# A change to a kernel

A Trainium2 kernel in raw Bass. Each change is traced through the code before it is run; then its result is given, and at the end why.

## The inputs

From the reference program:

~~~python
D_MODEL = 1024
BATCH = 1
SEQ = 256
DEPTH = 1
POOL_WINDOWS = (2, 4, 8, 16)
POOL_GROUPS = len(POOL_WINDOWS)
POOL_GROUP_W = 128
POOL_W = POOL_GROUPS * POOL_GROUP_W
GDN_HEADS = 8
GDN_DK = 128
GDN_DV = 128
GDN_W = GDN_HEADS * GDN_DK
GDN_CONV = 4
GDN_CHUNK = 64
N_BRANCH = 2
IN_SPLITS = (POOL_W,
             POOL_W + 3 * GDN_W,
             POOL_W + 4 * GDN_W,
             POOL_W + 4 * GDN_W + GDN_HEADS,
             POOL_W + 4 * GDN_W + 2 * GDN_HEADS)
IN_W = POOL_W + 4 * GDN_W + 2 * GDN_HEADS + N_BRANCH * D_MODEL
N_EXPERTS = 32
TOP_K = 4
EXPERT_HIDDEN = D_MODEL
SWIGLU_LIMIT = 7.0
SWIGLU_ALPHA = 1.702
MOE_BLOCK = 128
RMS_EPS = 1e-6
ADA_INIT_SCALE = 0.5
kernel_name = "hybrid_pool_gdn_moe_adaln"
_drawn_inputs = setup_inputs
def setup_inputs(seed: int = 0) -> dict:
    key = jax.random.key(seed)
    ks = jax.random.split(key, 26)
    L, D = DEPTH, D_MODEL
    nrm = lambda k, shape: jax.random.normal(k, shape, jnp.float32)
    fan = lambda k, shape, fan_in: nrm(k, shape) * fan_in ** -0.5
    dt = jnp.exp(jax.random.uniform(ks[11], (L, GDN_HEADS), jnp.float32,
                                    minval=math.log(1e-3), maxval=math.log(1e-1)))
    return {
        "x": nrm(ks[0], (BATCH, SEQ, D)),
        "c": nrm(ks[1], (BATCH, D)),
        "ada_w": fan(ks[2], (L, D, 6 * D), D) * ADA_INIT_SCALE,
        "ada_b": 0.01 * nrm(ks[3], (L, 6 * D)),
        "norm_mix_g": 1.0 + 0.05 * nrm(ks[4], (L, D)),
        "norm_ffn_g": 1.0 + 0.05 * nrm(ks[5], (L, D)),
        "w_in": fan(ks[6], (L, D, IN_W), D),
        "conv_w": fan(ks[7], (L, GDN_CONV, 3 * GDN_W), GDN_CONV),
        "pool_w": fan(ks[8], (L, POOL_GROUPS, POOL_GROUP_W, POOL_GROUP_W), POOL_GROUP_W),
        "pool_scale": 1.0 + 0.05 * nrm(ks[9], (L, POOL_W)),
        "a_log": jnp.log(jax.random.uniform(ks[10], (L, GDN_HEADS), jnp.float32, minval=1.0, maxval=16.0)),
        "dt_bias": dt + jnp.log(-jnp.expm1(-dt)),
        "gdn_norm_g": 1.0 + 0.05 * nrm(ks[12], (L, GDN_DV)),
        "w_pool_out": fan(ks[13], (L, POOL_W, D), POOL_W),
        "w_gdn_out": fan(ks[14], (L, GDN_W, D), GDN_W),
        "w_out": fan(ks[15], (L, D, D), D),
        "router_w": fan(ks[16], (L, D, N_EXPERTS), D),
        "router_b": 0.01 * nrm(ks[17], (L, N_EXPERTS)),
        "exp_w1": fan(ks[18], (L, N_EXPERTS, D, 2 * EXPERT_HIDDEN), D),
        "exp_b1": 0.01 * nrm(ks[19], (L, N_EXPERTS, 2 * EXPERT_HIDDEN)),
        "exp_w2": fan(ks[20], (L, N_EXPERTS, EXPERT_HIDDEN, D), EXPERT_HIDDEN),
        "exp_b2": 0.01 * nrm(ks[21], (L, N_EXPERTS, D)),
        "final_norm_g": 1.0 + 0.05 * nrm(ks[22], (D,)),
    }
def setup_inputs(seed=0):
    import zlib
    import numpy as np
    out = dict(_drawn_inputs(seed))
    spreads = {}
    factors = {'ada_b': 3.364,
     'norm_mix_g': 3.447,
     'pool_scale': 5.152,
     'a_log': 3.572,
     'gdn_norm_g': 7.455,
     'router_b': 49.232,
     'exp_b1': 64.0,
     'exp_b2': 64.0,
     'norm_ffn_g': 8.0}
    for name, (base, spread) in spreads.items():
        noise = np.random.default_rng([zlib.crc32(name.encode()), seed]).standard_normal(out[name].shape)
        drawn = base * np.exp(spread * noise) if base else spread * noise
        out[name] = __import__('jax').numpy.asarray(drawn.astype(out[name].dtype))
    for name, factor in factors.items():
        out[name] = (out[name] * factor).astype(out[name].dtype)
    return out
~~~

## The kernel

This version passes the check below. Parts that the changes do not touch are left out, as marked.

~~~python
from contextlib import ExitStack
import numpy as np
import concourse.bass as bass
from concourse import mybir
F32 = mybir.dt.float32
I32 = mybir.dt.int32
U32 = mybir.dt.uint32
ALU = mybir.AluOpType
ACT = mybir.ActivationFunctionType
AX = mybir.AxisListType
P = 128
D = 1024
S = 256
T = S // P
KC = D // P
HEADS = 8
HG = 4
HALF = P // 2
LEVELS = (2, 4, 8, 16, 32, 64)
WINDOWS = (2, 4, 8, 16)
POOL_W = 512
GDN_W = 1024
TAPS = 4
E = 32
TOPK = 4
SLOTS = 64
MAX_BLOCKS = E + TOPK * S // SLOTS
RING = 6
CW = 512
EPS = 1e-6
LIMIT = 7.0
ALPHA = 1.702
COL_POOL = 0
COL_QKV = POOL_W
COL_Z = COL_QKV + 3 * GDN_W
COL_BA = COL_Z + GDN_W
COL_GATE = COL_BA + 2 * HEADS
ROW_ADA_B = 0
ROW_C = 48
ROW_G1 = 56
ROW_G2 = 64
ROW_POOL = 72
ROW_GDN = 76
ROWS = 77
CONST = {}
# ... lines 46 to 52 left out
CONST_W = _at
# ... lines 54 to 57 left out
    def put(name, a):
        o, w = CONST[name]
        c[:, o:o + w] = a
# ... lines 61 to 81 left out
def program(nc, x, c, ada_w, ada_b, norm_mix_g, norm_ffn_g, w_in, conv_w, pool_w, pool_scale, a_log,
            dt_bias, gdn_norm_g, w_pool_out, w_gdn_out, w_out, router_w, router_b, exp_w1, exp_b1,
            exp_w2, exp_b2, final_norm_g, const, out):
    with ExitStack() as ctx:
        ctx.enter_context(nc.allow_non_contiguous_dma(reason="small parameter rows"))
        def sb(name, shape, dt=F32):
            return ctx.enter_context(nc.sbuf_tensor(name, shape, dt))
        def sem(name):
            return ctx.enter_context(nc.semaphore(name))
        ring = sb("ring", [P, RING, KC, CW])
        consts = sb("consts", [P, CONST_W])
        region_x = sb("region_x", [P, 2048])
        region_h = sb("region_h", [P, 2048])
        qkv = sb("qkv", [P, 24, S])
# ... lines 96 to 98 left out
        cols = sb("cols", [P, ROWS])
        conv_cols = sb("conv_cols", [P, TAPS, 24])
        mod = sb("mod", [P, 48])
        scale1 = sb("scale1", [P, KC])
        scale2 = sb("scale2", [P, KC])
        c_act = sb("c_act", [P, KC])
        rw = sb("rw", [P, KC, E])
        rb = sb("rb", [P, E])
        stat = sb("stat", [P, 2, 4])
# ... lines 108 to 110 left out
        small = sb("small", [P, 48])
        blocks_i = sb("blocks_i", [1, 2 * P + 1], I32)
        def const_tile(name):
            o, w = CONST[name]
            return consts[:, o:o + w]
        ident = const_tile("ident")
        ones = const_tile("ones")
        def over_heads(tile):
            return tile.unsqueeze(1).to_broadcast([P, HG, P])
        def per_head(a):
            return a.unsqueeze(2).to_broadcast([P, HG, P])
        xt = region_x[:, :].rearrange("p (t d) -> p t d", t=T)
        hT = region_h[:, :].rearrange("p (c s) -> p c s", c=KC)
# ... lines 124 to 132 left out
        wba = work[:, 8704:8832].rearrange("p (c n) -> p c n", c=KC)
        rows = work[:, 8832:8960]
        conv_rows = work[:, 8960:9088]
        ada_sum = region_z[:, :, :].rearrange("p (b a h) s -> p b a (h s)", b=2, a=2)
        def matrices(tensor, i):
            return tensor[:, i * 1024:(i + 1) * 1024].rearrange("p (t h n) -> p t h n", t=T, h=HG)
        decay = matrices(region_x, 0)
# ... lines 140 to 152 left out
        def take(n, parts=P):
            nonlocal m
            a = work[0:parts, m:m + n]
            m += n
            return a
# ... lines 158 to 191 left out
        bank = [ctx.enter_context(nc.psum_tensor(f"bank{i}", [P, 512], F32)) for i in range(8)]
        def pair(i):
            return bank[i][:, :].rearrange("p (a s) -> p a s", a=2)
        def quad(i):
            return bank[i][:, :].rearrange("p (h n) -> p h n", h=HG)
        const_in = sem("const_in")
        rows_in = sem("rows_in")
        x_in = sem("x_in")
        early_in = sem("early_in")
        b_in = sem("b_in")
        fin_in = sem("fin_in")
        out_done = sem("out_done")
        landed = [sem(f"landed{i}") for i in range(RING)]
        used = [sem(f"used{i}") for i in range(RING)]
        vec_chain = sem("vec_chain")
        pe_rows = sem("pe_rows")
        vec_cols = sem("vec_cols")
        act_c = sem("act_c")
        act_xsq = sem("act_xsq")
        act_xrms = sem("act_xrms")
        vec_xn = sem("vec_xn")
        pe_xT = sem("pe_xT")
        vec_adastep = sem("vec_adastep")
        vec_ada = sem("vec_ada")
        pe_ada = sem("pe_ada")
        vec_hT = sem("vec_hT")
# ... lines 218 to 322 left out
        vec_out = sem("vec_out")
        def cut(w, lo, n=CW):
            return w[0, :, lo:lo + n].rearrange("(c p) n -> p c n", p=P)
        def slot_as(i, c):
            return ring[:, i, :, :].rearrange("p c n -> p (c n)").rearrange("p (c n) -> p c n", c=c)
        chunks = [("ada", cut(ada_w, CW * i)) for i in range(4)]
        for i in range(6):
            chunks += [("qkv", cut(w_in, COL_QKV + CW * i)), ("ada2", cut(ada_w, CW * (4 + i)))]
        chunks += [("ada2", cut(ada_w, CW * 10)), ("pool", cut(w_in, COL_POOL)), ("ada2", cut(ada_w, CW * 11))]
# ... lines 332 to 334 left out
        chunks += [("gate1", cut(w_in, COL_GATE + D + CW * i)) for i in range(2)]
        chunks += [("gdn_out", cut(w_gdn_out, CW * i)) for i in range(2)]
        chunks += [("w_out", cut(w_out, CW * i)) for i in range(2)]
        chunk_no = {}
        for n, (kind, _) in enumerate(chunks):
            chunk_no.setdefault(kind, []).append(n)
        USES = len(chunks) // RING
# ... lines 342 to 344 left out
        def w_slot(n, j, k):
            return ring[:, n % RING, k, j * P:(j + 1) * P]
        block = ctx.enter_context(nc.Block())
        def further_blocks(eng, body):
            eng.wait_ge(vec_route, 1)
            count = eng.value_load(blocks_i[0:1, 2 * P:2 * P + 1], min_val=E, max_val=MAX_BLOCKS)
            with eng.Fori(1, count) as n:
                body(n)
            return count
        def at_least(eng, sem_, value):
            if not isinstance(value, int) or value > 0:
                eng.wait_ge(sem_, value)
        def expert_of(eng, n):
            return eng.value_load(blocks_i[0:1, bass.ds(n, 1)], min_val=0, max_val=E - 1)
        def start_of(eng, n):
            return eng.value_load(blocks_i[0:1, bass.ds(n + P, 1)], min_val=0, max_val=S - SLOTS)
        @block.sync
        def _(sp):
            sp.dma_start(rows[ROW_C:ROW_C + 8, :], c.rearrange("b (r n) -> (b r) n", n=P)).then_inc(rows_in, 16)
            sp.dma_start(rows[ROW_ADA_B:ROW_ADA_B + 48, :],
                         ada_b.rearrange("l (r n) -> (l r) n", n=P)).then_inc(rows_in, 16)
            sp.dma_start(consts[:, :], const).then_inc(const_in, 16)
            for t in range(T):
                sp.dma_start(xt[:, t, :], x[0, t * P:(t + 1) * P, :]).then_inc(x_in, 16)
            sp.wait_ge(rows_in, 16 * 10)
            for n, (kind, src) in enumerate(chunks):
                if n >= RING:
                    sp.wait_ge(used[n % RING], n // RING)
                dst = slot_as(n % RING, 4) if kind == "pool_out" else ring[:, n % RING, :, :]
                sp.dma_start(dst, src).then_inc(landed[n % RING], 16)
            def stream(n):
                e = 0 if isinstance(n, int) else expert_of(sp, n)
                for s in range(RING):
                    src = w1_dram[e, :, 2 * s:2 * s + 2, :] if s < 4 else w2_dram[e, s - 4]
                    sp.wait_ge(used[s], n + USES)
                    sp.dma_start(slot_as(s, 2), src).then_inc(landed[s], 16)
            stream(0)
            further_blocks(sp, stream)
            for t in range(T):
                sp.wait_ge(vec_out, t + 1)
                sp.dma_start(out[0, t * P:(t + 1) * P, :], fin[:, t, :]).then_inc(out_done, 16)
            sp.wait_ge(out_done, 16 * T)
        @block.gpsimd
        def _(pool):
            pool.dma_start(pw, pool_w[0].rearrange("g p n -> p g n")).then_inc(early_in, 16)
            pool.dma_start(wba, cut(w_in, COL_BA, 2 * HEADS)).then_inc(early_in, 16)
            pool.dma_start(small[:, 0:8], dt_bias[0].partition_broadcast(P)).then_inc(early_in, 16)
            pool.dma_start(small[:, 8:16], a_log[0].partition_broadcast(P)).then_inc(early_in, 16)
            pool.dma_start(rb[:, :], router_b[0].partition_broadcast(P)).then_inc(early_in, 16)
            pool.dma_start(rw[:, :, :], router_w[0].rearrange("(c p) n -> p c n", p=P)).then_inc(early_in, 16)
            for i in range(8):
                pool.wait_ge(act_silu, i + 1)
                src = qkv[:, 2 * i:2 * i + 2, :].rearrange("p a s -> p (a s)")
                nc.gpsimd.tensor_tensor(sq[:, i, :], src, src, ALU.mult).then_inc(pool_sq, 1)
            for g in range(2):
                for t in range(T):
                    b = 2 * g + t
                    pool.wait_ge(act_decay, b + 1)
                    nc.gpsimd.tensor_tensor(decay[:, t], decay[:, t], over_heads(const_tile("strict")), ALU.mult)
                    nc.gpsimd.tensor_tensor(decayT[:, t], decayT[:, t], over_heads(const_tile("causal")),
                                            ALU.mult).then_inc(pool_decay, 1)
                for t in range(T):
                    b = 2 * g + t
                    pool.wait_ge(vec_l, b + 1)
                    nc.gpsimd.tensor_tensor(inv[:, t], decay[:, t], over_heads(const_tile("off1")),
                                            ALU.mult).then_inc(pool_off, 1)
                    pool.wait_ge(vec_lT, b + 1)
                    nc.gpsimd.tensor_tensor(invT[:, t], lT[:, t], over_heads(const_tile("off1T")),
                                            ALU.mult).then_inc(pool_off, 1)
                for i, s in enumerate(LEVELS):
                    for t in range(T):
                        if i:
                            pool.wait_ge(pe_prod, 12 * g + 2 * (i - 1) + t + 1)
                        nc.gpsimd.tensor_tensor(off[:, t], lT[:, t], over_heads(const_tile(f"off{s}T")),
                                                ALU.mult).then_inc(pool_off, 1)
            pool.wait_ge(vec_w, 2)
            for b in range(4):
                pool.wait_ge(vec_o, b + 1)
                nc.gpsimd.tensor_tensor(o_sq[:, b, :], o_flat[:, b, :], o_flat[:, b, :], ALU.mult).then_inc(pool_osq, 1)
            for i in range(2):
                at = slice(i * SLOTS, i * SLOTS + E)
                pool.dma_start(b1_rows[at, :], exp_b1[0][:, i * D:(i + 1) * D]).then_inc(b_in, 16)
                pool.dma_start(b2_rows[at, :], exp_b2[0][:, i * 512:(i + 1) * 512]).then_inc(b_in, 16)
            pool.dma_start(fin_g, final_norm_g.partition_broadcast(P)).then_inc(fin_in, 16)
        @block.scalar
        def _(act):
            for j in range(TAPS):
                act.dma_start(conv_rows[24 * j:24 * j + 24, :],
                              conv_w[0, j, :].rearrange("(r n) -> r n", n=P)).then_inc(rows_in, 16)
            for row, src, n in ((ROW_G1, norm_mix_g, 8), (ROW_G2, norm_ffn_g, 8), (ROW_POOL, pool_scale, 4),
                                (ROW_GDN, gdn_norm_g, 1)):
                act.dma_start(rows[row:row + n, :], src.rearrange("l (r n) -> (l r) n", n=P)).then_inc(rows_in, 16)
            act.wait_ge(vec_cols, 1)
            nc.scalar.activation(c_act[:, :], cols[:, ROW_C:ROW_C + 8], ACT.Silu).then_inc(act_c, 1)
            act.wait_ge(x_in, 16 * T)
            for t in range(T):
                nc.scalar.activation(region_y[:, 4 * t:4 * t + 4, :].rearrange("p c s -> p (c s)"), xt[:, t, :],
                                     ACT.Square, accum_out=stat[:, 0, t:t + 1]).then_inc(act_xsq, 1)
            act.wait_ge(act_xsq, 2)
            act.wait_ge(vec_cols, 2)
            nc.scalar.activation(stat[:, 0, 2:4], stat[:, 0, 0:2], ACT.Sqrt, scale=1.0 / D,
                                 bias=small[:, 16:17]).then_inc(act_xrms, 1)
            for i in range(12):
                act.wait_ge(vec_conv, i + 1)
                a = qkv[:, 2 * i:2 * i + 2, :]
                nc.scalar.activation(a, a, ACT.Silu).then_inc(act_silu, 1)
            act.wait_ge(pe_ba, 1)
            act.wait_ge(vec_ba, 1)
            nc.scalar.activation(heads_in[:, BETA], bank[4][:, 0:32].rearrange("p (t n) -> p t n", t=T)[:, :, 0:8],
                                 ACT.Sigmoid).then_inc(act_ba, 1)
            for i in range(4):
                if i == 2:
                    act.wait_ge(vec_ba, 2)
                    nc.scalar.activation(heads_in[:, EMAG], heads_in[:, MAG], ACT.Exp, scale=-1.0)
                    nc.scalar.activation(small[:, 24:32], small[:, 8:16], ACT.Exp).then_inc(act_ba, 1)
                act.wait_ge(pe_pair, 14 + i + 1)
                nc.scalar.activation(region_y[:, 2 * i:2 * i + 2, :], pair((14 + i) % 4),
                                     ACT.Sigmoid).then_inc(act_pair, 1)
            act.wait_ge(pe_ssq, 1)
            nc.scalar.activation(norms, bank[4][0:2 * HEADS, 0:S], ACT.Sqrt, scale=const_tile("qscale")[0:2 * HEADS, :],
                                 bias=small[0:2 * HEADS, 17:18]).then_inc(act_norm, 1)
            act.wait_ge(vec_g, 2)
            nc.scalar.activation(heads_in[:, EG:KDF + 1], heads_in[:, EG:KDF + 1], ACT.Exp).then_inc(act_ba, 1)
            def z_copy(i):
                act.wait_ge(pe_z, i + 1)
                nc.scalar.activation(region_z[:, 2 * i:2 * i + 2, :], pair(7), ACT.Silu).then_inc(act_z, 1)
            def gate1_copy(i):
                act.wait_ge(pe_gate1, i + 1)
                nc.scalar.activation(gate1[:, 2 * i:2 * i + 2, :], pair(6 + i % 2), ACT.Sigmoid).then_inc(act_gate1, 1)
            for g in range(2):
                for t in range(T):
# ... lines 476 to 481 left out
                for i in range(len(LEVELS)):
                    for t in range(T):
                        act.wait_ge(pe_prod, 12 * g + 2 * i + t + 1)
                        nc.scalar.activation(prod[:, t], quad(3 * t + 1), ACT.Copy).then_inc(act_prod, 1)
                for t in range(T):
                    act.wait_ge(pe_uw, 2 * g + t + 1)
# ... lines 488 to 522 left out
            def gathered(m):
                act.wait_ge(pe_gather, m + 1)
                at_least(act, pe_xturn, m)
                nc.scalar.activation(x_nat, bank[3][:, :], ACT.Copy).then_inc(act_xnat, 1)
            def turned_x(m):
                act.wait_ge(pe_xturn, m + 1)
                nc.scalar.activation(xT.rearrange("p c a s -> p (c a s)"), bank[3][:, :], ACT.Copy).then_inc(act_xT, 1)
            def turned_act(n, b):
                act.wait_ge(pe_actT, 2 * n + b + 1)
                nc.scalar.activation(actT[:, b].rearrange("p c a s -> p (c a s)"), bank[b][:, 0:256],
                                     ACT.Copy).then_inc(act_actT, 1)
            def serve(n):
                for b in range(2):
                    act.wait_ge(vec_glu, 2 * n + b + 1)
                    at_least(act, vec_act, 2 * n + b - 1)
                    nc.scalar.activation(sig[:, b, :], glu[:, b, :], ACT.Sigmoid, scale=ALPHA).then_inc(act_sig, 1)
                gathered(n + 1)
                act.wait_ge(pe_selT, n + 1)
                nc.scalar.activation(wselT, bank[2][:, 0:T * P], ACT.Copy).then_inc(act_selT, 1)
                turned_act(n, 0)
                turned_x(n + 1)
                turned_act(n, 1)
# ... lines 545 to 548 left out
            for i in range(4):
                act.wait_ge(vec_fin, i + 1)
                nc.scalar.activation(fin_sq[:, i // 2, (i % 2) * 512:(i % 2 + 1) * 512],
                                     fin[:, i // 2, (i % 2) * 512:(i % 2 + 1) * 512], ACT.Square,
                                     accum_out=stat[:, 0, i:i + 1]).then_inc(act_fin, 1)
            for t in range(T):
                act.wait_ge(vec_rms, 2 * t + 1)
                nc.scalar.activation(stat[:, 1, t:t + 1], stat[:, 1, t:t + 1], ACT.Sqrt, scale=1.0 / D,
                                     bias=small[:, 16:17]).then_inc(act_rms, 1)
        @block.tensor
        def _(pe):
            def arrived(n):
                pe.wait_ge(landed[n % RING], 16 * (n // RING + 1))
            done_chunk = []
            def free_slot(n):
                done_chunk.append(n)
            def carry(mm):
                if done_chunk:
                    mm.then_inc(used[done_chunk.pop() % RING], 1)
            def project(out_ap, n, j, rhs, kc=KC, w=None):
                for k in range(kc):
                    mm = nc.tensor.matmul(out_ap, w(k) if w else w_slot(n, j, k), rhs[:, k, :],
                                          start=(k == 0), stop=(k == kc - 1))
                    if k == 0:
                        carry(mm)
                return mm
            pe.wait_ge(const_in, 16)
            pe.wait_ge(rows_in, 16 * 10)
            nc.tensor.transpose(bank[6][:, 0:ROWS], rows[0:ROWS, :], ident[0:ROWS, 0:ROWS])
            nc.tensor.transpose(bank[6][:, 128:128 + 96], conv_rows[0:96, :], ident[0:96, 0:96]).then_inc(pe_rows, 1)
            pe.wait_ge(vec_xn, 2)
            for f in range(KC):
                for t in range(T):
                    mm = nc.tensor.transpose(pair(f // 2)[:, f % 2, t * P:(t + 1) * P],
                                             xt[:, t, f * P:(f + 1) * P], ident)
            mm.then_inc(pe_xT, 1)
            def ada_columns(n, out_ap):
                pe.wait_ge(vec_ada, n + 1)
                slot = (chunk_no["ada"] + chunk_no["ada2"])[n] % RING
                for j in range(4):
                    mm = nc.tensor.matmul(out_ap[:, j:j + 1], ada_sum[:, n % 2, 0, j * P:(j + 1) * P],
                                          ones[:, 0:1], start=True, stop=True)
                    if j == 0:
                        mm.then_inc(used[slot], 1)
                mm.then_inc(pe_ada, 1)
            for n in range(4):
                ada_columns(n, bank[5][:, 4 * n:4 * n + 4])
            pe.wait_ge(vec_hT, 1)
            released = {}
            for i in range(12):
                released[i] = (vec_conv, i + 1)
# ... lines 600 to 603 left out
            def pair_of(i, n, j, rhs, kc=KC, w=None):
                if i >= 4:
                    pe.wait_ge(*released[i - 4])
                for a in range(2):
                    mm = project(pair(i % 4)[:, a, :], n, j + a, rhs, kc, w and (lambda k, a=a: w(k, a)))
                mm.then_inc(pe_pair, 1)
                return mm
            def ada2_columns(m):
                ada_columns(4 + m, bank[7][:, 4 * m:4 * m + 4])
            for i in range(12):
                n = chunk_no["qkv"][i // 2]
                arrived(n)
# ... lines 616 to 663 left out
            def pool_out_pair(i):
                pair_of(18 + i, n, 0, y_pool, 4, lambda k, a: wp[:, k, (2 * i + a) * P:(2 * i + a + 1) * P])
# ... lines 666 to 679 left out
            def z_pair(i):
                n = chunk_no["z"][i // 2]
                arrived(n)
                pe.wait_ge(*((act_z, i) if i else (vec_mod2, 1)))
                for a in range(2):
                    mm = project(pair(7)[:, a, :], n, 2 * (i % 2) + a, hT)
                mm.then_inc(pe_z, 1)
                if i % 2:
                    free_slot(n)
            def gate1_pair(i):
                n = chunk_no["gate1"][i // 2]
                arrived(n)
                if i == 1:
                    pe.wait_ge(act_z, 4)
                if i > 1:
                    pe.wait_ge(act_gate1, i - 1)
                for a in range(2):
                    mm = project(pair(6 + i % 2)[:, a, :], n, 2 * (i % 2) + a, hT)
                mm.then_inc(pe_gate1, 1)
                if i % 2:
                    free_slot(n)
# ... lines 701 to 794 left out
            def tail_pair(i, n, b, rhs):
                for a in range(2):
                    mm = project(pair(b)[:, a, :], n, 2 * (i % 2) + a, rhs)
                mm.then_inc(pe_tail, 1)
                if i % 2:
                    free_slot(n)
# ... lines 801 to 860 left out
                mm = nc.tensor.matmul(bank[5][:, t * E:(t + 1) * E], const_tile("before"), mask[:, t, :],
                                      start=True, stop=(t == 0))
# ... lines 863 to 868 left out
            def gather(m):
                pe.wait_ge(vec_sel, m + 1)
                at_least(pe, act_xT, m)
                for t in range(T):
                    for h in range(2):
                        mm = nc.tensor.matmul(bank[3][h * SLOTS:(h + 1) * SLOTS, :], sel[:, t, :],
                                              h2[:, t, h * 512:(h + 1) * 512], start=(t == 0), stop=(t == T - 1))
                mm.then_inc(pe_gather, 1)
            def turn_x(m):
                pe.wait_ge(act_xnat, m + 1)
                for c in range(4):
                    mm = nc.tensor.transpose(bank[3][:, c * P:(c + 1) * P], x_nat[:, c * P:(c + 1) * P], ident)
                mm.then_inc(pe_xturn, 1)
            def turn_act(n, b):
                pe.wait_ge(vec_act, 2 * n + b + 1)
                for c in range(2):
                    mm = nc.tensor.transpose(bank[b][:, c * P:(c + 1) * P], act_nat[:, b, c * P:(c + 1) * P], ident)
                mm.then_inc(pe_actT, 1)
            def bias(n):
                pe.wait_ge(act_xT, n + 1)
                pe.wait_ge(vec_onehot, n + 1)
                for h in range(2):
                    for b in range(2):
                        nc.tensor.matmul(bank[b][h * SLOTS:(h + 1) * SLOTS, :], onehot[b * SLOTS:b * SLOTS + E, :],
                                         b1_rows[b * SLOTS:b * SLOTS + E, h * 512:(h + 1) * 512],
                                         start=True, stop=False)
            def hidden(n, q, i, b):
                c = 2 * q + i
                for h in range(2):
                    lo = b * D + h * 512
                    mm = nc.tensor.matmul(bank[b][h * SLOTS:(h + 1) * SLOTS, :], xT[:, c % 4, c // 4, :],
                                          slot_as(q, 2)[:, i, lo:lo + 512], start=False, stop=(c == KC - 1))
                return mm
# ... lines 902 to 915 left out
            def w2_chunk(n, b):
                pe.wait_ge(act_actT, 2 * n + b + 1)
                pe.wait_ge(landed[4 + b], 16 * (n + USES + 1))
                for h in range(2):
                    for c in range(2):
                        for o in range(2):
                            lo = c * D + o * 512
                            mm = nc.tensor.matmul(bank[2][o * SLOTS:(o + 1) * SLOTS, :], actT[:, b, c, h, :],
                                                  slot_as(4 + b, 2)[:, h, lo:lo + 512],
                                                  start=(b + h + c == 0), stop=(b + h + c == 3))
                mm.then_inc(used[4 + b], 1)
            def combine(n, last=False):
                pe.wait_ge(vec_y, n + 1)
                pe.wait_ge(act_selT, n + 1)
                for t in range(T):
                    for h in range(2):
                        at = slice(h * SLOTS, (h + 1) * SLOTS)
                        mm = nc.tensor.matmul(bank[4 + 2 * t + h][:, :], wselT[at, t * P:(t + 1) * P], y_nat[at, :],
                                              start=False, stop=last, skip_group_check=True)
                    if last:
                        mm.then_inc(pe_moe, 1)
            def biases_out():
                pe.wait_ge(vec_route, 1)
                pe.wait_ge(vec_b2, 2)
                for t in range(T):
                    for h in range(2):
                        at = slice(h * SLOTS, h * SLOTS + E)
                        nc.tensor.matmul(bank[4 + 2 * t + h][:, :], gatewT[at, t * P:(t + 1) * P], b2_rows[at, :],
                                         start=True, stop=False, skip_group_check=True)
            def turn_sel(n):
                pe.wait_ge(vec_wsel, n + 1)
                for t in range(T):
                    mm = nc.tensor.transpose(bank[2][:, t * P:(t + 1) * P],
                                             wsel[:, t].rearrange("p a s -> p (a s)"), ident)
                mm.then_inc(pe_selT, 1)
            def finish_block(n):
                turn_sel(n)
                turn_act(n, 0)
                turn_x(n + 1)
                turn_act(n, 1)
                pe.wait_ge(act_selT, n + 1)
                w2_chunk(n, 0)
                w2_chunk(n, 1)
            def serve(n):
                bias(n)
                for q in range(4):
                    w1_chunk(n, q)
                gather(n + 1)
                combine(n - 1)
                finish_block(n)
# ... lines 966 to 968 left out
            nc.tensor.matmul(bank[6][:, 32:32 + E], blocks_row, const_tile("causal")[0:E, 0:E],
                             start=True, stop=True).then_inc(pe_ends, 1)
            turn_x(0)
            pe.wait_ge(b_in, 16 * 4)
# ... lines 973 to 991 left out
        def _(dve):
            chain = [0]
            def link(*steps):
                for ins in steps:
                    chain[0] += 1
                    ins.then_inc(vec_chain, 1)
                dve.wait_ge(vec_chain, chain[0])
            tt, ts, stt = nc.vector.tensor_tensor, nc.vector.tensor_scalar, nc.vector.scalar_tensor_tensor
            copy, recip = nc.vector.tensor_copy, nc.vector.reciprocal
            link(nc.vector.memset(small[:, 16:17], EPS))
            dve.wait_ge(const_in, 16)
            ts(small[:, 17:18], const_tile("qscale"), EPS, None, ALU.mult)
            dve.wait_ge(pe_rows, 1)
            copy(cols[:, :], bank[6][:, 0:ROWS]).then_inc(vec_cols, 1)
            copy(conv_cols[:, :, :], bank[6][:, 128:128 + 96].rearrange("p (j b) -> p j b", j=TAPS)).then_inc(vec_cols, 1)
            dve.wait_ge(vec_cols, 2)
            dve.wait_ge(act_xrms, 1)
            link(recip(stat[:, 0, 2:4], stat[:, 0, 2:4]))
            for t in range(T):
                ts(xt[:, t, :], xt[:, t, :], stat[:, 0, 2 + t:3 + t], None, ALU.mult).then_inc(vec_xn, 1)
            def ada_sums(n, place):
                dve.wait_ge(landed[place % RING], 16 * (place // RING + 1))
                if n > 1:
                    dve.wait_ge(pe_ada, n - 1)
                w = ring[:, place % RING, :, :]
                for k in range(KC):
                    half = ada_sum[:, n % 2, k % 2, :]
                    if k > 1:
                        dve.wait_ge(vec_adastep, KC * n + k - 1)
                        ins = stt(half, w[:, k, :], c_act[:, k:k + 1], half, ALU.mult, ALU.add)
                    else:
                        ins = ts(half, w[:, k, :], c_act[:, k:k + 1], None, ALU.mult)
                    ins.then_inc(vec_adastep, 1)
                dve.wait_ge(vec_adastep, KC * n + KC)
                tt(ada_sum[:, n % 2, 0, :], ada_sum[:, n % 2, 0, :], ada_sum[:, n % 2, 1, :], ALU.add)\
                    .then_inc(vec_ada, 1)
            dve.wait_ge(act_c, 1)
            for n in range(4):
                ada_sums(n, chunk_no["ada"][n])
            dve.wait_ge(pe_ada, 4)
            link(tt(mod[:, 0:16], bank[5][:, 0:16], cols[:, 0:16], ALU.add))
            link(stt(scale1[:, :], mod[:, 8:16], 1.0, cols[:, ROW_G1:ROW_G1 + 8], ALU.add, ALU.mult))
            dve.wait_ge(pe_xT, 1)
            for f in range(KC):
                ins = ts(hT[:, f, :], pair(f // 2)[:, f % 2, :], scale1[:, f:f + 1], mod[:, f:f + 1], ALU.mult, ALU.add)
            ins.then_inc(vec_hT, 1)
            for i in range(12):
                dve.wait_ge(pe_pair, i + 1)
                src = pair(i % 4)
# ... lines 1041 to 1053 left out
                    else:
                        steps[1].then_inc(vec_conv, 1)
                if i % 2:
                    ada_sums(4 + i // 2, chunk_no["ada2"][i // 2])
            for m in (6, 7):
                ada_sums(4 + m, chunk_no["ada2"][m])
            dve.wait_ge(pe_ba, 1)
            dve.wait_ge(early_in, 16 * 6)
            tt(heads_in[:, APLUS], bank[4][:, 0:32].rearrange("p (t n) -> p t n", t=T)[:, :, 8:16],
               small[:, 0:8].unsqueeze(1).to_broadcast([P, T, HEADS]), ALU.add).then_inc(vec_ba, 1)
            dve.wait_ge(vec_ba, 1)
            stt(heads_in[:, MAG], heads_in[:, APLUS], -1.0, heads_in[:, APLUS], ALU.mult, ALU.max).then_inc(vec_ba, 1)
            for i in range(2):
                dve.wait_ge(pe_pair, 12 + i + 1)
                copy(u_pool[:, 2 * i:2 * i + 2, :], pair(i)).then_inc(vec_pair, 1)
            dve.wait_ge(vec_pair, 2)
            src, held = u_pool, (pool_a, pool_b)
# ... lines 1071 to 1073 left out
                     copy(dst[:, i:4, 0:w], src[:, i:4, 0:w]))
                src = dst
            counts = const_tile("count").rearrange("p (g n) -> p g n", g=4)
            dve.wait_ge(const_in, 16)
            for i, w in enumerate(WINDOWS):
                src = held[i % 2]
                link(tt(pool_b[:, i, 0:16], src[:, i, 0:16], counts[:, i, :], ALU.mult),
# ... lines 1081 to 1099 left out
                ins = ts(y_pool[:, i, :], pair(4 + i // 2)[:, i % 2, :], cols[:, ROW_POOL + i:ROW_POOL + i + 1], None,
                         ALU.mult)
            ins.then_inc(vec_ypool, 1)
            dve.wait_ge(pe_ada, 12)
            link(tt(mod[:, 16:48], bank[7][:, 0:32], cols[:, 16:48], ALU.add))
            stt(scale2[:, :], mod[:, 32:40], 1.0, cols[:, ROW_G2:ROW_G2 + 8], ALU.add, ALU.mult).then_inc(vec_mod2, 1)
            dve.wait_ge(act_norm, 1)
            recip(norms, norms).then_inc(vec_rnorm, 1)
            for i in range(8):
                dve.wait_ge(pe_norm, i + 1)
                a = qkv[:, 2 * i:2 * i + 2, :]
                tt(a, a, pair(4 + i % 2), ALU.mult).then_inc(vec_norm, 1)
            for i in range(4):
                dve.wait_ge(pe_pair, 18 + i + 1)
                a = region_y[:, 2 * i:2 * i + 2, :]
                dve.wait_ge(act_pair, i + 1)
                tt(a, a, pair((18 + i) % 4), ALU.mult).then_inc(vec_pair, 1)
            dve.wait_ge(act_ba, 3)
            link(tt(heads_in[:, BEG], heads_in[:, BETA], heads_in[:, EG], ALU.mult))
            def squares(b):
                dve.wait_ge(pool_osq, b + 1)
                nc.vector.tensor_reduce(small[:, 32 + HG * b:32 + HG * (b + 1)],
                                        o_sq[:, b, :].rearrange("p (h n) -> p h n", h=HG),
                                        AX.X, ALU.add).then_inc(vec_ossq, 1)
            def norm_output(b):
                dve.wait_ge(act_orms, b + 1)
                rms = small[:, 32 + HG * b:32 + HG * (b + 1)]
                link(recip(rms, rms))
                a = o_flat[:, b, :].rearrange("p (h n) -> p h n", h=HG)
                tt(a, a, per_head(rms), ALU.mult).then_inc(vec_on, 1)
# ... lines 1130 to 1132 left out
                def head(what, t, h):
                    return heads_in[:, what, t, HG * g + h:HG * g + h + 1]
                lo, hi = slice(0, HALF), slice(HALF, P)
                def heads(what, t):
                    return per_head(heads_in[:, what, t, HG * g:HG * g + HG])
# ... lines 1138 to 1258 left out
            def select(e, start):
                for t in range(T):
                    ins = ts(sel[:, t, :], slots[:, bass.ds(start, SLOTS)],
                             slot_of[:, t, bass.ds(e, 1)], None, ALU.is_equal)
                ins.then_inc(vec_sel, 1)
            def mark(e):
                ts(onehot, ones[:, 0:SLOTS], const_tile("expert")[:, bass.ds(e, 1)], None, ALU.mult)\
                    .then_inc(vec_onehot, 1)
# ... lines 1267 to 1278 left out
            row = const_tile("row")
# ... lines 1280 to 1310 left out
            def gated(n, b):
                at_least(dve, vec_act, 2 * n + b - 1)
                src = bank[b][:, :].rearrange("p (i a) -> p a i", a=2)
                ts(glu[:, b, :], src[:, 0, :], LIMIT, None, ALU.min).then_inc(vec_glu, 1)
                ts(lin[:, b, :], src[:, 1, :], LIMIT, -LIMIT, ALU.min, ALU.max).then_inc(vec_lin, 1)
                dve.wait_ge(vec_lin, 4 * n + 2 * b + 1)
                stt(lin[:, b, :], lin[:, b, :], 1.0, glu[:, b, :], ALU.add, ALU.mult).then_inc(vec_lin, 1)
                dve.wait_ge(vec_lin, 4 * n + 2 * b + 2)
                dve.wait_ge(act_sig, 2 * n + b + 1)
                at_least(dve, pe_actT, 2 * n + b - 1)
                tt(act_nat[:, b, :].rearrange("q (c p) -> q p c", c=2), lin[:, b, :].rearrange("q (p c) -> q p c", c=2),
                   sig[:, b, :].rearrange("q (p c) -> q p c", c=2), ALU.mult).then_inc(vec_act, 1)
# ... lines 1323 to 1361 left out
_INS = ["x", "c", "ada_w", "ada_b", "norm_mix_g", "norm_ffn_g", "w_in", "conv_w", "pool_w", "pool_scale", "a_log",
        "dt_bias", "gdn_norm_g", "w_pool_out", "w_gdn_out", "w_out", "router_w", "router_b", "exp_w1", "exp_b1",
        "exp_w2", "exp_b2", "final_norm_g"]
_OUT = (1, S, D)
def kernel(**inputs):
# ... lines 1367 to 1372 left out
    for name in _INS:
        a = _np.ascontiguousarray(inputs[name])
        arrays[f"in_{name}_dram"] = a
        args.append(nc.dram_tensor(f"in_{name}_dram", a.shape, _mybir.dt.from_np(a.dtype), kind="ExternalInput").ap())
    arrays["in_const_dram"] = constants()
    args.append(nc.dram_tensor("in_const_dram", (P, CONST_W), _mybir.dt.float32, kind="ExternalInput").ap())
    args.append(nc.dram_tensor("out_0_dram", _OUT, _mybir.dt.float32, kind="ExternalOutput").ap())
# ... lines 1380 to 1383 left out
~~~

## The check

Each version is built for the chip and then run in the instruction-level simulator with its race detector on. The run must end, and the outputs must be finite and agree with the reference within bounds. A version can fail by a data race, a semaphore race, a deadlock, NaN or inf, wrong values, a read of memory that it has not written, or a refusal by the build. The simulator fills memory that was never written with NaN and refuses most reads of bytes that still belong to an earlier tile.

## Change 1, to the kernel above

~~~diff
--- before.py
+++ after.py
@@ -35,8 +35,8 @@
 COL_Z = COL_QKV + 3 * GDN_W
 COL_BA = COL_Z + GDN_W
 COL_GATE = COL_BA + 2 * HEADS
-ROW_ADA_B = 0
-ROW_C = 48
+ROW_C = 0
+ROW_ADA_B = 8
 ROW_G1 = 56
 ROW_G2 = 64
 ROW_POOL = 72
@@ -133,6 +133,7 @@
         wba = work[:, 8704:8832].rearrange("p (c n) -> p c n", c=KC)
         rows = work[:, 8832:8960]
         conv_rows = work[:, 8960:9088]
+        ada_row = qkv[:, 22:24, :].rearrange("p a s -> p (a s)")
         ada_sum = region_z[:, :, :].rearrange("p (b a h) s -> p b a (h s)", b=2, a=2)
         def matrices(tensor, i):
             return tensor[:, i * 1024:(i + 1) * 1024].rearrange("p (t h n) -> p t h n", t=T, h=HG)
@@ -196,6 +197,8 @@
             return bank[i][:, :].rearrange("p (h n) -> p h n", h=HG)
         const_in = sem("const_in")
         rows_in = sem("rows_in")
+        c_in = sem("c_in")
+        tables_in = sem("tables_in")
         x_in = sem("x_in")
         early_in = sem("early_in")
         b_in = sem("b_in")
@@ -204,8 +207,12 @@
         landed = [sem(f"landed{i}") for i in range(RING)]
         used = [sem(f"used{i}") for i in range(RING)]
         vec_chain = sem("vec_chain")
+        pe_c = sem("pe_c")
+        act_adarow = sem("act_adarow")
+        pe_adacol = sem("pe_adacol")
         pe_rows = sem("pe_rows")
         vec_cols = sem("vec_cols")
+        vec_eps = sem("vec_eps")
         act_c = sem("act_c")
         act_xsq = sem("act_xsq")
         act_xrms = sem("act_xrms")
@@ -325,7 +332,8 @@
             return w[0, :, lo:lo + n].rearrange("(c p) n -> p c n", p=P)
         def slot_as(i, c):
             return ring[:, i, :, :].rearrange("p c n -> p (c n)").rearrange("p (c n) -> p c n", c=c)
-        chunks = [("ada", cut(ada_w, CW * i)) for i in range(4)]
+        chunks = [("ada", ada_w[0, 2 * P * q:2 * P * (q + 1), 0:2 * D].rearrange("(c p) n -> p c n", p=P))
+                  for q in range(4)]
         for i in range(6):
             chunks += [("qkv", cut(w_in, COL_QKV + CW * i)), ("ada2", cut(ada_w, CW * (4 + i)))]
         chunks += [("ada2", cut(ada_w, CW * 10)), ("pool", cut(w_in, COL_POOL)), ("ada2", cut(ada_w, CW * 11))]
@@ -335,6 +343,7 @@
         chunks += [("gate1", cut(w_in, COL_GATE + D + CW * i)) for i in range(2)]
         chunks += [("gdn_out", cut(w_gdn_out, CW * i)) for i in range(2)]
         chunks += [("w_out", cut(w_out, CW * i)) for i in range(2)]
+        parts_of = {"ada": 2, "pool_out": 4}
         chunk_no = {}
         for n, (kind, _) in enumerate(chunks):
             chunk_no.setdefault(kind, []).append(n)
@@ -360,18 +369,19 @@
             return eng.value_load(blocks_i[0:1, bass.ds(n + P, 1)], min_val=0, max_val=S - SLOTS)
         @block.sync
         def _(sp):
-            sp.dma_start(rows[ROW_C:ROW_C + 8, :], c.rearrange("b (r n) -> (b r) n", n=P)).then_inc(rows_in, 16)
-            sp.dma_start(rows[ROW_ADA_B:ROW_ADA_B + 48, :],
-                         ada_b.rearrange("l (r n) -> (l r) n", n=P)).then_inc(rows_in, 16)
-            sp.dma_start(consts[:, :], const).then_inc(const_in, 16)
+            sp.dma_start(rows[ROW_C:ROW_C + 8, :], c.rearrange("b (r n) -> (b r) n", n=P)).then_inc(c_in, 16)
+            sp.dma_start(consts[:, 0:2 * P], const[:, 0:2 * P]).then_inc(const_in, 16)
             for t in range(T):
                 sp.dma_start(xt[:, t, :], x[0, t * P:(t + 1) * P, :]).then_inc(x_in, 16)
-            sp.wait_ge(rows_in, 16 * 10)
             for n, (kind, src) in enumerate(chunks):
                 if n >= RING:
                     sp.wait_ge(used[n % RING], n // RING)
-                dst = slot_as(n % RING, 4) if kind == "pool_out" else ring[:, n % RING, :, :]
+                dst = ring[:, n % RING, :, :]
+                if kind in parts_of:
+                    dst = slot_as(n % RING, parts_of[kind])
                 sp.dma_start(dst, src).then_inc(landed[n % RING], 16)
+                if n == RING - 1:
+                    sp.dma_start(consts[:, 2 * P:CONST_W], const[:, 2 * P:CONST_W]).then_inc(tables_in, 16)
             def stream(n):
                 e = 0 if isinstance(n, int) else expert_of(sp, n)
                 for s in range(RING):
@@ -428,22 +438,26 @@
             pool.dma_start(fin_g, final_norm_g.partition_broadcast(P)).then_inc(fin_in, 16)
         @block.scalar
         def _(act):
+            act.dma_start(rows[ROW_ADA_B:ROW_ADA_B + 48, :],
+                          ada_b.rearrange("l (r n) -> (l r) n", n=P)).then_inc(rows_in, 16)
             for j in range(TAPS):
                 act.dma_start(conv_rows[24 * j:24 * j + 24, :],
                               conv_w[0, j, :].rearrange("(r n) -> r n", n=P)).then_inc(rows_in, 16)
             for row, src, n in ((ROW_G1, norm_mix_g, 8), (ROW_G2, norm_ffn_g, 8), (ROW_POOL, pool_scale, 4),
                                 (ROW_GDN, gdn_norm_g, 1)):
                 act.dma_start(rows[row:row + n, :], src.rearrange("l (r n) -> (l r) n", n=P)).then_inc(rows_in, 16)
-            act.wait_ge(vec_cols, 1)
-            nc.scalar.activation(c_act[:, :], cols[:, ROW_C:ROW_C + 8], ACT.Silu).then_inc(act_c, 1)
+            act.wait_ge(pe_c, 1)
+            nc.scalar.activation(c_act[:, :], bank[7][:, 0:8], ACT.Silu).then_inc(act_c, 1)
             act.wait_ge(x_in, 16 * T)
             for t in range(T):
                 nc.scalar.activation(region_y[:, 4 * t:4 * t + 4, :].rearrange("p c s -> p (c s)"), xt[:, t, :],
                                      ACT.Square, accum_out=stat[:, 0, t:t + 1]).then_inc(act_xsq, 1)
             act.wait_ge(act_xsq, 2)
-            act.wait_ge(vec_cols, 2)
+            act.wait_ge(vec_eps, 1)
             nc.scalar.activation(stat[:, 0, 2:4], stat[:, 0, 0:2], ACT.Sqrt, scale=1.0 / D,
                                  bias=small[:, 16:17]).then_inc(act_xrms, 1)
+            act.wait_ge(used[3], 1)
+            nc.scalar.activation(ada_row, bank[5][:, :], ACT.Copy).then_inc(act_adarow, 1)
             for i in range(12):
                 act.wait_ge(vec_conv, i + 1)
                 a = qkv[:, 2 * i:2 * i + 2, :]
@@ -565,35 +579,57 @@
             def carry(mm):
                 if done_chunk:
                     mm.then_inc(used[done_chunk.pop() % RING], 1)
-            def project(out_ap, n, j, rhs, kc=KC, w=None):
+            def project(out_ap, n, j, rhs, kc=KC, w=None, each=None):
                 for k in range(kc):
+                    if each:
+                        pe.wait_ge(each, k + 1)
                     mm = nc.tensor.matmul(out_ap, w(k) if w else w_slot(n, j, k), rhs[:, k, :],
                                           start=(k == 0), stop=(k == kc - 1))
                     if k == 0:
                         carry(mm)
                 return mm
+            def ada_rows(q):
+                arrived(q)
+                w = slot_as(q % RING, 2)
+                for i in range(2):
+                    for j in range(4):
+                        mm = nc.tensor.matmul(bank[5][32 * j:32 * j + 32, :],
+                                              c_act[:, 2 * q + i:2 * q + i + 1].to_broadcast([P, 32]),
+                                              w[:, i, CW * j:CW * (j + 1)],
+                                              start=(q + i == 0), stop=(q == 3 and i == 1))
+                mm.then_inc(used[q % RING], 1)
             pe.wait_ge(const_in, 16)
-            pe.wait_ge(rows_in, 16 * 10)
-            nc.tensor.transpose(bank[6][:, 0:ROWS], rows[0:ROWS, :], ident[0:ROWS, 0:ROWS])
-            nc.tensor.transpose(bank[6][:, 128:128 + 96], conv_rows[0:96, :], ident[0:96, 0:96]).then_inc(pe_rows, 1)
+            pe.wait_ge(c_in, 16)
+            nc.tensor.transpose(bank[7][:, 0:8], rows[ROW_C:ROW_C + 8, :], ident[0:8, 0:8]).then_inc(pe_c, 1)
+            pe.wait_ge(act_c, 1)
+            ada_rows(0)
             pe.wait_ge(vec_xn, 2)
             for f in range(KC):
                 for t in range(T):
                     mm = nc.tensor.transpose(pair(f // 2)[:, f % 2, t * P:(t + 1) * P],
                                              xt[:, t, f * P:(f + 1) * P], ident)
             mm.then_inc(pe_xT, 1)
+            ada_rows(1)
+            ada_rows(2)
+            pe.wait_ge(rows_in, 16 * 9)
+            nc.tensor.transpose(bank[6][:, 0:ROWS], rows[0:ROWS, :], ident[0:ROWS, 0:ROWS])
+            nc.tensor.transpose(bank[6][:, 128:128 + 96], conv_rows[0:96, :], ident[0:96, 0:96]).then_inc(pe_rows, 1)
+            ada_rows(3)
+            pe.wait_ge(act_adarow, 1)
+            for m in range(16):
+                at = slice(32 * (m // 4), 32 * (m // 4) + 32)
+                mm = nc.tensor.matmul(bank[4][:, m:m + 1], ada_row[at, (m % 4) * P:(m % 4 + 1) * P],
+                                      ident[at, 32 * (m // 4):32 * (m // 4) + 1], start=True, stop=True)
+            mm.then_inc(pe_adacol, 1)
             def ada_columns(n, out_ap):
                 pe.wait_ge(vec_ada, n + 1)
-                slot = (chunk_no["ada"] + chunk_no["ada2"])[n] % RING
+                slot = chunk_no["ada2"][n] % RING
                 for j in range(4):
                     mm = nc.tensor.matmul(out_ap[:, j:j + 1], ada_sum[:, n % 2, 0, j * P:(j + 1) * P],
                                           ones[:, 0:1], start=True, stop=True)
                     if j == 0:
                         mm.then_inc(used[slot], 1)
                 mm.then_inc(pe_ada, 1)
-            for n in range(4):
-                ada_columns(n, bank[5][:, 4 * n:4 * n + 4])
-            pe.wait_ge(vec_hT, 1)
             released = {}
             for i in range(12):
                 released[i] = (vec_conv, i + 1)
@@ -604,12 +640,15 @@
             def pair_of(i, n, j, rhs, kc=KC, w=None):
                 if i >= 4:
                     pe.wait_ge(*released[i - 4])
+                elif i:
+                    pe.wait_ge(vec_hT, KC)
                 for a in range(2):
-                    mm = project(pair(i % 4)[:, a, :], n, j + a, rhs, kc, w and (lambda k, a=a: w(k, a)))
+                    mm = project(pair(i % 4)[:, a, :], n, j + a, rhs, kc, w and (lambda k, a=a: w(k, a)),
+                                 vec_hT if i + a == 0 else None)
                 mm.then_inc(pe_pair, 1)
                 return mm
             def ada2_columns(m):
-                ada_columns(4 + m, bank[7][:, 4 * m:4 * m + 4])
+                ada_columns(m, bank[7][:, 4 * m:4 * m + 4])
             for i in range(12):
                 n = chunk_no["qkv"][i // 2]
                 arrived(n)
@@ -998,17 +1037,15 @@
                 dve.wait_ge(vec_chain, chain[0])
             tt, ts, stt = nc.vector.tensor_tensor, nc.vector.tensor_scalar, nc.vector.scalar_tensor_tensor
             copy, recip = nc.vector.tensor_copy, nc.vector.reciprocal
-            link(nc.vector.memset(small[:, 16:17], EPS))
-            dve.wait_ge(const_in, 16)
-            ts(small[:, 17:18], const_tile("qscale"), EPS, None, ALU.mult)
+            nc.vector.memset(small[:, 16:17], EPS).then_inc(vec_eps, 1)
+            dve.wait_ge(act_xrms, 1)
+            link(recip(stat[:, 0, 2:4], stat[:, 0, 2:4]))
+            for t in range(T):
+                ts(xt[:, t, :], xt[:, t, :], stat[:, 0, 2 + t:3 + t], None, ALU.mult).then_inc(vec_xn, 1)
             dve.wait_ge(pe_rows, 1)
             copy(cols[:, :], bank[6][:, 0:ROWS]).then_inc(vec_cols, 1)
             copy(conv_cols[:, :, :], bank[6][:, 128:128 + 96].rearrange("p (j b) -> p j b", j=TAPS)).then_inc(vec_cols, 1)
             dve.wait_ge(vec_cols, 2)
-            dve.wait_ge(act_xrms, 1)
-            link(recip(stat[:, 0, 2:4], stat[:, 0, 2:4]))
-            for t in range(T):
-                ts(xt[:, t, :], xt[:, t, :], stat[:, 0, 2 + t:3 + t], None, ALU.mult).then_inc(vec_xn, 1)
             def ada_sums(n, place):
                 dve.wait_ge(landed[place % RING], 16 * (place // RING + 1))
                 if n > 1:
@@ -1025,16 +1062,13 @@
                 dve.wait_ge(vec_adastep, KC * n + KC)
                 tt(ada_sum[:, n % 2, 0, :], ada_sum[:, n % 2, 0, :], ada_sum[:, n % 2, 1, :], ALU.add)\
                     .then_inc(vec_ada, 1)
-            dve.wait_ge(act_c, 1)
-            for n in range(4):
-                ada_sums(n, chunk_no["ada"][n])
-            dve.wait_ge(pe_ada, 4)
-            link(tt(mod[:, 0:16], bank[5][:, 0:16], cols[:, 0:16], ALU.add))
+            dve.wait_ge(pe_adacol, 1)
+            link(tt(mod[:, 0:16], bank[4][:, 0:16], cols[:, ROW_ADA_B:ROW_ADA_B + 16], ALU.add))
             link(stt(scale1[:, :], mod[:, 8:16], 1.0, cols[:, ROW_G1:ROW_G1 + 8], ALU.add, ALU.mult))
             dve.wait_ge(pe_xT, 1)
             for f in range(KC):
                 ins = ts(hT[:, f, :], pair(f // 2)[:, f % 2, :], scale1[:, f:f + 1], mod[:, f:f + 1], ALU.mult, ALU.add)
-            ins.then_inc(vec_hT, 1)
+                ins.then_inc(vec_hT, 1)
             for i in range(12):
                 dve.wait_ge(pe_pair, i + 1)
                 src = pair(i % 4)
@@ -1054,9 +1088,9 @@
                     else:
                         steps[1].then_inc(vec_conv, 1)
                 if i % 2:
-                    ada_sums(4 + i // 2, chunk_no["ada2"][i // 2])
+                    ada_sums(i // 2, chunk_no["ada2"][i // 2])
             for m in (6, 7):
-                ada_sums(4 + m, chunk_no["ada2"][m])
+                ada_sums(m, chunk_no["ada2"][m])
             dve.wait_ge(pe_ba, 1)
             dve.wait_ge(early_in, 16 * 6)
             tt(heads_in[:, APLUS], bank[4][:, 0:32].rearrange("p (t n) -> p t n", t=T)[:, :, 8:16],
@@ -1074,7 +1108,8 @@
                      copy(dst[:, i:4, 0:w], src[:, i:4, 0:w]))
                 src = dst
             counts = const_tile("count").rearrange("p (g n) -> p g n", g=4)
-            dve.wait_ge(const_in, 16)
+            dve.wait_ge(tables_in, 16)
+            ts(small[:, 17:18], const_tile("qscale"), EPS, None, ALU.mult)
             for i, w in enumerate(WINDOWS):
                 src = held[i % 2]
                 link(tt(pool_b[:, i, 0:16], src[:, i, 0:16], counts[:, i, :], ALU.mult),
@@ -1100,8 +1135,8 @@
                 ins = ts(y_pool[:, i, :], pair(4 + i // 2)[:, i % 2, :], cols[:, ROW_POOL + i:ROW_POOL + i + 1], None,
                          ALU.mult)
             ins.then_inc(vec_ypool, 1)
-            dve.wait_ge(pe_ada, 12)
-            link(tt(mod[:, 16:48], bank[7][:, 0:32], cols[:, 16:48], ALU.add))
+            dve.wait_ge(pe_ada, 8)
+            link(tt(mod[:, 16:48], bank[7][:, 0:32], cols[:, ROW_ADA_B + 16:ROW_ADA_B + 48], ALU.add))
             stt(scale2[:, :], mod[:, 32:40], 1.0, cols[:, ROW_G2:ROW_G2 + 8], ALU.add, ALU.mult).then_inc(vec_mod2, 1)
             dve.wait_ge(act_norm, 1)
             recip(norms, norms).then_inc(vec_rnorm, 1)
~~~

### Trace

1. Hunks in order.
- `ROW_C = 0`, `ROW_ADA_B = 8`: row layout of `rows` and `cols`.
- New `ada_row` over `qkv[:, 22:24, :]`, shape [128, 512].
- New semaphores `c_in`, `tables_in`, `pe_c`, `act_adarow`, `pe_adacol`, `vec_eps`.
- "ada" chunks become [128, 2, 2048]; `parts_of` picks `slot_as`.
- SP: `c` on `c_in`; consts split at column 256; `rows_in` wait dropped; rest on `tables_in`.
- ACT: loads `ada_b`; Silu from `bank[7]`; waits `vec_eps`; copies `bank[5]` to `ada_row`.
- PE: `project(each=)`, `ada_rows` into `bank[5]`, transposes into banks 7 and 6, 16 matmuls into `bank[4]`, `ada_columns` renumbered, `vec_hT` waits moved into `pair_of`.
- DVE: reordered start, `mod` from `bank[4]`, `vec_hT` per chunk, `ada_sums` renumbered, `small[:, 17:18]` moved, `pe_ada` 8.

2. Row layout. `c` fills rows 0..7, `ada_b` rows 8..55, `ROW_G1` starts at 56. The reads `cols[:, 8:24]` and `cols[:, 24:56]` match. `rows_in` now counts 1 + 4 + 4 = 9 DMAs, and PE waits `16 * 9`, the full count. The `rows[0:77]` transpose also needs `c`, and `pe.wait_ge(c_in, 16)` precedes it.

3. Chunks and slots. An ada chunk is 2 x 2048 = 4096 floats per partition; a slot is 8 x 512 = 4096. `ada_rows(q)` waits `landed[q] >= 16` and raises `used[q]` once for q = 0..3. SP's chunk 6 waits `used[0] >= 1`, chunk 9 `used[3] >= 1`. ACT's `wait_ge(used[3], 1)`: could the second increment slip in? Chunk 9 is ada2 number 1, released in `ada_columns(1)`, behind `pe.wait_ge(act_adarow, 1)`. The value 1 has one source.

4. `ada_rows` arithmetic. Weight row 256q + 128i + p pairs with `c_act[p, 2q+i]`, which holds silu(c[128(2q+i)+p]) after the transpose. Each j writes partitions 32j..32j+31 of `bank[5]`, 512 columns. Do four `start=True` matmuls in one bank wipe each other? The Trainium skill, "PSUM — Partial Sum Buffer", states that the flag clears only the written quadrants and that different column tiles may use one bank together. The groups are independent; the transposes in between go to banks 0..3 and 6. `pe.wait_ge(act_c, 1)` orders the `c_act` read.

5. Constants. The layout of `CONST` is left out; `ident` and `ones` lying in columns 0..255 cannot be confirmed from printed lines. Table readers printed on Pool sit behind `act_decay`; ACT's `qscale` and `small[:, 17:18]` reads sit behind `pe_ssq`, whose increment is left out. No printed line shows a fault or closes this place.

6. Renumbering. `ada_sums(n)` runs n = 0..7: `vec_adastep` waits `8n + k - 1`, giving 1..6 for n = 0, then 8; n = 7 ends at 64. `pe_ada` reaches 8, matching the new wait. `bank[7]` is read by the Silu before `act_c`, which PE waits on before `ada2_columns` overwrites it. The removed `dve.wait_ge(act_c, 1)` is covered through `pe_rows`, raised after PE's wait on `act_c`.

7. `vec_hT`. Pair 0, a = 0, writes `bank[0][:, 0:256]` after `vec_hT >= 1`. DVE instruction f = 0 reads those columns, f = 1 reads `bank[0][:, 256:512]`. With `vec_hT == 1` the matmul k = 0 may write columns 0..255 of bank 0 while f = 1 reads columns 256..511 of the same bank, all partitions. The PSUM page cited in step 4 states that two engines on one bank and quadrant collide even at disjoint columns. Only `pe.wait_ge(each, k + 1)` stands between them, and at k = 0 it asks for 1, not 2. This is an unordered bank conflict. Pairs 1..3 wait `vec_hT >= 8`, and a = 1 follows the wait for 8, so those close.

8. The 16 column matmuls, which run before step 7's. For m: `at = 32*(m//4) .. +32`, stationary `ada_row[at, ...]` is [32, 128], moving `ident[at, 32*(m//4)]` is [32, 1] with a one in its first row. Values: output column m = `ada_row[32j, (m%4)*128 + p]` = mod element 512j + 128(m%4) + p = 128m + p, as required. Each writes its own column with `start=True`; only bits are cleared, so data survive.

9. Row tiles of those matmuls. m = 0..3 contract over partitions 0..31, m = 4..7 over 32..63, m = 8..11 over 64..95, m = 12..15 over 96..127. The Trainium skill, "TensorE: Matmul & The Clock Gate", states that the row tile comes from the operands' start partition and that matmuls in distinct row groups run concurrently. All write `bank[4][:, m:m + 1]`, 128 partitions, one bank. The PSUM page warns that different row tiles cannot write one bank at the same time and that software must synchronise them. Between m = 3 and m = 4 there is no wait: the only increment is `mm.then_inc(pe_adacol, 1)` after the loop. The passing `combine` and `bias` alternate row halves but send each half to its own bank (`bank[4 + 2 * t + h]`, `bank[b]`), which shows the rule being kept there. Here it is broken at m = 4, 8 and 12 on every schedule.

10. Legality of the operands. Start partitions 0, 32, 64, 96 are the listed tile positions, and both operands of a column matmul start together. `c_act[...].to_broadcast([P, 32])` is a step-0 stationary operand in fp32; the Trainium skill does not say whether that is refused. No printed rule gives a refusal.

11. `ada_row` lifetime. ACT writes it after `used[3]`; PE reads it after `act_adarow`; DVE's convolution writes `qkv[:, 22:24]` only after `pe_pair >= 12`, downstream of `pe_adacol`. Later reuse of banks 4 and 5 by PE follows `vec_hT`, raised after the `mod` read of bank 4, and `act_adarow`.

12. Deadlock. `vec_eps` 1, `act_xrms`, `vec_xn` 2, `pe_xT`, `pe_rows`, `used[3]`, `act_adarow`, `pe_adacol`, `vec_hT` form a chain with no back edge. SP issues chunks 0..5 without waits.

13. Weighing. Values, counts and waits otherwise agree. First in order is step 9: row-tiled matmuls into `bank[4]` with nothing between them, present on every schedule. Second is step 7: PE writing bank 0 while DVE may still read it. Both are PSUM bank conflicts, so the expected failure is a data race; a refusal over the broadcast operand is a lesser possibility.

Verdict before the run: it fails with a data race (chance of passing: 22 in 100).

### Result

The version failed with a data race.

~~~text
PsumBankConflict: PSUM bank conflict (core 0): PE WRITE(bank4) and the earlier PE WRITE(bank4) both use PSUM bank 4, partitions 0-31, and nothing orders them: the earlier instruction is PE instruction #55 and engine PE is only synchronized with PE instructions through #51. PSUM collision: two Tensor Engine matmuls from different row tiles (stationary operands at SBUF partitions 0 and 32, tiling mode 32x128) write the same PSUM bank quadrant (partitions 0-127 and 0-127) without ordering. The PE array runs different row tiles of one tiling mode concurrently; on trn2 this is NRT error 1004 (PSUM_COLLISION) at 4 or more fp32 columns per matmul and silently wrong sums at 1-2 columns.
Prior Instruction I-634 :  PE Matmult out=[dt.float32@bank4_set+3:[[512, 128], [1, 1]]] in=[dt.float32@consts_set:[[2306, 32], [1, 1]], dt.float32@qkv_set+6016:[[6144, 32], [1, 128]]] start_tensor_calc=True stop_tensor_calc=True tile_size=(32, 128) tile_position=(0, 0) 
Current Instruction I-635 :  PE Matmult out=[dt.float32@bank4_set+4:[[512, 128], [1, 1]]] in=[dt.float32@consts_set+73824:[[2306, 32], [1, 1]], dt.float32@qkv_set+202240:[[6144, 32], [1, 128]]] start_tensor_calc=True stop_tensor_calc=True tile_size=(32, 128) tile_position=(32, 0) 
  F
~~~

## Trying a fix

Step 9 found it: I-634 is m = 3 (output `bank4_set+3`, row tile 0), PE instruction #55; I-635 is m = 4 (`bank4_set+4`, row tile 32). A repair must remove the row tiles, order them or give them different banks. Step 7's bank 0 conflict also needs mending: k = 0 must wait for two.

~~~diff
--- before.py
+++ after.py
@@ -583,5 +583,5 @@
                 for k in range(kc):
                     if each:
-                        pe.wait_ge(each, k + 1)
+                        pe.wait_ge(each, max(k + 1, 2))
                     mm = nc.tensor.matmul(out_ap, w(k) if w else w_slot(n, j, k), rhs[:, k, :],
                                           start=(k == 0), stop=(k == kc - 1))
@@ -618,7 +618,6 @@
             pe.wait_ge(act_adarow, 1)
             for m in range(16):
-                at = slice(32 * (m // 4), 32 * (m // 4) + 32)
-                mm = nc.tensor.matmul(bank[4][:, m:m + 1], ada_row[at, (m % 4) * P:(m % 4 + 1) * P],
-                                      ident[at, 32 * (m // 4):32 * (m // 4) + 1], start=True, stop=True)
+                mm = nc.tensor.matmul(bank[4][:, m:m + 1], ada_row[:, (m % 4) * P:(m % 4 + 1) * P],
+                                      ident[:, 32 * (m // 4):32 * (m // 4) + 1], start=True, stop=True)
             mm.then_inc(pe_adacol, 1)
             def ada_columns(n, out_ap):
~~~

All 16 matmuls now contract 128 partitions in one row tile; each `ident` column picks row 32j, and the other rows add zero because `ada_rows` fills all of `ada_row` with finite values. Waiting for `vec_hT` 2 puts both DVE reads of bank 0 before the first projection. No count changes. The main risk is a left-out reader of the late tables that does not follow `tables_in`, as in step 5; passing is still likelier than not. Chance of passing: 77 in 100.

The patched version passed the check.

The pass bears out the cause for `bank[4]`: with operands of 128 partitions no second row tile is left, so the fault is cured without an added wait. The other hunk, `max(k + 1, 2)`, was not run alone, so a report on bank 0 is not proven; it gives up starting the first projection beside DVE's f = 1. The late-table risk did not show in this run; the patched version was not run on a chip.

## Why change 1 failed

The rule, from the message and the Trainium skill, "PSUM — Partial Sum Buffer": different row tiles of one tiling mode may not write one bank and quadrant at the same time, and software must order them. Before the change, `ada_columns` took all 128 partitions of `ada_sum` and `ones`, one row tile. A chip would meet this fault: at one column per matmul both sources give silently wrong sums.

The trace in hindsight. Step 9 decided it. Step 3 miscounts: chunks 5, 7 and 9 are ada2 numbers 0, 1 and 2, so chunk 9 is released in `ada_columns(2)`, not `ada_columns(1)`. Its conclusion stands, since that call also follows `pe.wait_ge(act_adarow, 1)`.

Step 7's conflict is not reported by the failing run, which stops earlier; no run has it without the first fault. Before the change `vec_hT` rose once, after f = 7, so DVE's reads of the bank were over.

Step 10's doubt is settled for the build: the broadcast `c_act` operand was accepted. On step 5, the failing run's offset 73824 = 32 x 2306 + 32 places `ident` at column 0, and the patched version passed with the split at column 256.

To carry over. When a change adds matmuls whose operands are slices of fewer than 128 partitions with a start partition that moves along the loop, list the row tile and the output bank of each trip. Two trips with different row tiles of one tiling mode and the same bank and quadrant must be ordered, as by a semaphore wait or an explicit drain, or be given different banks as in `combine`, even when their columns are disjoint. Where the unused rows hold finite values and can be multiplied by zero, operands over all 128 partitions remove the row tiles instead.
